# A change to a kernel

A Trainium2 kernel in raw Bass. Each change is traced through the code before it is run; then its result is given, and at the end why.

## The inputs

From the reference program:

~~~python
D_MODEL = 1024
BATCH = 1
SEQ = 256
DEPTH = 2
N_MIXERS = 2
N_META = 16
N_HEADS = 16
QK_NOPE_DIM = 64
QK_ROPE_DIM = 32
QK_HEAD_DIM = QK_NOPE_DIM + QK_ROPE_DIM
V_HEAD_DIM = 64
Q_LORA_RANK = 384
KV_LORA_RANK = 256
ROPE_THETA = 10000.0
Q_BLOCK = 128
POOL_WINDOWS = (2, 4, 8, 16)
N_POOL_GROUPS = len(POOL_WINDOWS)
POOL_GROUP_DIM = D_MODEL // N_POOL_GROUPS
D_FF = 2816
CONV_WIDTH = 3
NORM_EPS = 1e-6
N_MLA_LAYERS = len(range(0, DEPTH, N_MIXERS))
N_POOL_LAYERS = DEPTH - N_MLA_LAYERS
DEPTH_2 = 1
GLA_HEADS = 4
GLA_DK = 64
GLA_DV = 128
GLA_QK_DIM = GLA_HEADS * GLA_DK
GLA_V_DIM = GLA_HEADS * GLA_DV
GATE_RANK = 16
GATE_NORMALIZER = 16.0
CHUNK = 64
CONV_DIM = 512
IN_SPLITS = (GLA_QK_DIM, GLA_QK_DIM, GLA_V_DIM, GLA_V_DIM, GATE_RANK, CONV_DIM, CONV_DIM, CONV_DIM)
IN_DIM = sum(IN_SPLITS)
MIX_DIM = GLA_V_DIM + CONV_DIM
FFN_HIDDEN = int(math.ceil(8 * D_MODEL / 3 / 256) * 256)
PLE_DIM = 256
_drawn_inputs = setup_inputs
def setup_inputs(seed=0):
    out = dict(first_inputs(seed))
    for name, value in second_inputs(seed + 1).items():
        if name != "x":
            out[name + "_2"] = value
    return out
def setup_inputs(seed=0):
    import zlib
    import numpy as np
    out = dict(_drawn_inputs(seed))
    spreads = {}
    factors = {'ffn_conv_b': 4.541, 'b_gate_2': 7.221, 'gn_g_2': 7.096, 'ln2_g_2': 3.187, 'ln3_g_2': 8.0}
    for name, (base, spread) in spreads.items():
        noise = np.random.default_rng([zlib.crc32(name.encode()), seed]).standard_normal(out[name].shape)
        drawn = base * np.exp(spread * noise) if base else spread * noise
        out[name] = __import__('jax').numpy.asarray(drawn.astype(out[name].dtype))
    for name, factor in factors.items():
        out[name] = (out[name] * factor).astype(out[name].dtype)
    return out
~~~

## The kernel

This version passes the check below. Parts that the changes do not touch are left out, as marked.

~~~python
from contextlib import ExitStack
import numpy as np
import concourse.bass as bass
from concourse import mybir
F32 = mybir.dt.float32
F32R = mybir.dt.float32r
BF16 = mybir.dt.bfloat16
I32 = mybir.dt.int32
# ... lines 9 to 15 stand in the diff
DC = D // P
META, SEQ = 16, 256
T1 = META + SEQ
HISTORY = 2
FF = 2816
FC = FF // P
NH, NOPE, ROPE, VD = 16, 64, 32, 64
QR, KVR = 384, 256
QC, KC = QR // P, KVR // P
TQ = 96
QT = [(0, 96), (96, 96), (192, 80)]
TILES = [(0, P), (P, P), (2 * P, T1 - 2 * P)]
TT = QT
WIN_COLS = [min(t0 + n + 15, T1) - t0 for t0, n in TT]
# ... lines 30 to 32 left out
SCALE = float(NOPE + ROPE) ** -0.5
# ... lines 34 to 37 left out
LEVEL_ORDER = [DIAGONAL] + list(range(8))
FIRST_LEVEL = LEVEL_ORDER[0]
# ... lines 40 to 51 stand in the diff
def _place(names):
    at = 0
# ... lines 54 to 57 left out
NPAR = _place([("mix_pre0", 8), ("mix_pre1", 8), ("mix_post0", 8), ("mix_post1", 8),
               ("ffn_pre0", 8), ("ffn_pre1", 8), ("ffn_post0", 8), ("ffn_post1", 8),
               ("q_norm", QC), ("kv_norm", KC), ("pool_scale", 8),
               ("cw0", 3 * 2 * FC), ("cw1", 3 * 2 * FC), ("cb0", 2 * FC), ("cb1", 2 * FC),
# ... lines 62 to 68 stand in the diff
    ("pool", 1, 16, 2 * len(QT) + 8, "avavavvvvvvvvv"),
    ("up1", FC, 16, 2, "v"), ("down1", DC, 22, 1, "a"),
# ... lines 71 to 77 left out
FIRST_UNIT, FIRST_BLOCK, UNITS, BLOCKS = {}, {}, [], []
for _name, _units, _tiles, _blocks, _eng in STREAM:
    FIRST_UNIT[_name], FIRST_BLOCK[_name] = len(UNITS), len(BLOCKS)
    for _u in range(_units):
# ... lines 82 to 88 stand in the diff
        _eng = _engs
BY_NAME = {s[0]: s for s in STREAM}
# ... lines 91 to 97 stand in the diff
    first = n
    while first > 0 and not pool_share(first - 1):
# ... lines 100 to 105 left out
class Steps:
    def __init__(self, engine, sem, marks):
        self.engine, self.sem, self.marks = engine, sem, marks
# ... lines 109 to 116 left out
    def step(self, name=None):
        self.n += 1
        if name is not None:
            self.marks[name] = (self.engine, self.n, self.label if self.i is not None else None)
        return self.sem, 1
    def now(self):
        return self.sem, self.n if self.i is None else self.i * self.stride + self.n
def program(nc, dram, marks, final):
    ctx = ExitStack()
    with ctx:
        def sb(name, shape, dt=F32, stack=None):
            return (stack or ctx).enter_context(nc.sbuf_tensor(name, shape, dt))
        def sem(name):
            return ctx.enter_context(nc.semaphore(name))
        step_sems = {e: sem(f"{e}_steps") for e in ("vector", "scalar", "pool", "tensor")}
        def done(name, i=None):
            engine, n, loop = marks.get(name, ("scalar", 1, None))
            stride = marks.get(("stride", engine, loop), 1)
            if final and name not in marks:
                raise KeyError(name)
            if isinstance(i, tuple):
                i, n = i[0], n - i[1] * stride
            return step_sems[engine], n if i is None else i * stride + n
        products = sem("products")
# ... lines 141 to 147 stand in the diff
        p_in = sem("p_in")
        k_rope_in = sem("k_rope_in")
        q_rope_in = [sem(f"q_rope_in_{i}") for i in range(4)]
        out_written = sem("out_written")
        raw = [sb(f"raw{s}", [P, SLOT]) for s in range(2)]
        wh = [sb(f"w_high{s}", [P, SLOT], F32R) for s in range(2)]
        wl = [sb(f"w_low{s}", [P, SLOT], F32R) for s in range(2)]
        par = sb("par", [P, NPAR])
        ident = sb("ident", [P, P])
        ones = sb("ones", [P, P])
        h = sb("h", [P, DC, T1])
        m = sb("m", [P, DC, T1])
        uh = sb("u_high", [P, DC, T1], F32R)
        ul = sb("u_low", [P, DC, T1], F32R)
        acc = sb("acc", [P, 2, 3 * P])
        sq = sb("sq", [P, 2, 3 * P])
        rows = sb("r_rows", [P, T1])
        nt = sb("norm_t", [P, 8])
        eps_w = sb("eps_weights", [P, P])
        over = sb("mean_weights", [P, len(MEAN_OF)])
# ... lines 168 to 170 left out
        warm = sb("warm", [P, 1])
# ... lines 172 to 176 left out
        Q = sb("q_heads", [P, NH, T1], stack=mla)
# ... lines 178 to 183 left out
        rope = sb("rope", [P, 2, T1], stack=att)
        ropeR = sb("rope_r", [P, 2, T1], stack=att)
        rb = sb("rope_b", [P, T1], stack=att)
        kr = sb("k_rope", [P, T1], stack=att)
# ... lines 188 to 216 left out
        bank = [ctx.enter_context(nc.psum_tensor(f"bank{b}", [P, 512], F32)) for b in range(8)]
        latent_sq = [sq[:, 0, 0:T1], sq[:, 1, 0:T1]] + [m[:, c, :] for c in (5, 6, 7)]
# ... lines 219 to 223 left out
        def pcol(name, j=0, n=1):
            return par[:, bass.ds(PCOLS[name] + j, n)]
        block = ctx.enter_context(nc.Block())
        def through(n):
            return UNITS[n]["first"] + UNITS[n]["blocks"]
        def first_pieces():
            w = UNITS[0]["tiles"] * P // PIECES
            return [slice(p * w, (p + 1) * w) for p in range(PIECES)]
        @block.sync
        def _(sp):
            sp.dma_start(par[:, 0:DC], dram["par"][:, 0:DC]).then_inc(gains_in, 16)
            for p, cols in enumerate(first_pieces()):
# ... lines 236 to 241 stand in the diff
                if shared:
                    sp.wait_ge(low_parts_g, n - 1)
            def q_rope_out(q4):
                sp.wait_ge(*done(f"q rope {q4}"))
                sp.wait_ge(freed["v"], BLOCKS[FIRST_BLOCK["uqr"] + q4]["freed"])
# ... lines 247 to 250 left out
            for name, units, tiles, _, _ in STREAM:
                n0, cols, src = FIRST_UNIT[name], tiles * P, dram["w_" + name]
                if units < 8:
                    for u in range(units):
                        n = n0 + u
                        if n == 0:
                            continue
# ... lines 258 to 263 stand in the diff
                        sp.dma_start(dst, from_).then_inc(loaded[n % 2], 16)
                        if name == "uk":
                            sp.wait_ge(*done("k rope full"))
                            sp.dma_start(K[64:P, :, :], kr[64:P, :].unsqueeze(1).to_broadcast([64, NH, T1]))\
                                .then_inc(k_rope_in, 16)
                        if name == "uv":
                            q_rope_out(0)
                        if name == "wo" and u == 0:
# ... lines 272 to 278 stand in the diff
                    apart = 4 if not pool_share(n0 + 2) else 2 if not pool_share(n0 - 1) else 0
                    for u in range(apart):
                        slot_free(n0 + u, pool_share(n0 + u - 2))
                        sp.dma_start(raw[(n0 + u) % 2][:, 0:cols], src[u, :, :]).then_inc(loaded[(n0 + u) % 2], 16)
                    with sp.Fori(0, (units - apart) // 2) as i:
# ... lines 284 to 288 left out
                if name == "down0":
                    sp.wait_ge(*done("att out 7 low"))
                    sp.dma_start(wm[:, :, :], dram["window_means"]).then_inc(tables_in, 16)
# ... lines 292 to 317 left out
        def _(pe):
# ... lines 319 to 336 left out
            def unit(n, T, xs, chunk_ready=None, middle=None, i=None, order=None, first_low=None, between={}):
                U = UNITS[n]
# ... lines 339 to 345 left out
                for at, k in enumerate(order or range(kc)):
# ... lines 347 to 362 left out
                    for b in range(nb):
                        hi, lo = weights(n, k * nb + b)
                        if low_ready is not None:
                            last = nc.tensor.matmul(out[b], hi, xs[1][:, k, 0:T], start=False, stop=at == kc - 1)
                        else:
# ... lines 368 to 380 stand in the diff
                        rhi, rlo = operands(b, k)
                        if middle is not None and b == U["blocks"] - 1 and k == kc // 2:
                            middle()
                        last = three(bank[BLOCKS[U["first"] + b]["bank"]][:, 0:T], hi, lo, rhi, rlo,
                                     k == 0, k == kc - 1)
                    last.then_inc(products, 1)
            def norm_sums(name, after, squares, last_chunk=False, over_what=None, late=(DC - 1,)):
                n, sums = len(squares), bank[NORM_BANK]
                what = over_what or [OVER_D] * n
                pe.wait_ge(*done(*after) if isinstance(after, tuple) else done(after))
                nc.tensor.matmul(sums[:, 0:n], eps_w[:, :], ones[:, 0:n], start=True, stop=False,
                                 skip_group_check=True)
                for c, x in enumerate(squares):
                    last = nc.tensor.matmul(sums[:, c:c + 1], x, over[:, what[c]:what[c] + 1], start=False,
                                            stop=not last_chunk and c == n - 1, skip_group_check=True)
                for k in late if last_chunk else ():
                    if k == DC - 1:
                        last_sums(name, n)
                    else:
                        chunk_sums(name, n, k)
                if not last_chunk:
                    last.then_inc(*S.step(f"{name} sums"))
# ... lines 403 to 414 left out
            def norm_rows(name, outs, first=0, signal=None):
                pe.wait_ge(*done(f"{name} inverse"))
                for c, out in enumerate(outs):
                    unit_rows = ident if name in BY_SQRT else row_ident
                    last = nc.tensor.matmul(out, ny[:, first + c:first + c + 1].to_broadcast([P, P]), unit_rows[:, 0:out.shape[1]],
                                            start=True, stop=True)
                last.then_inc(*S.step(signal or f"{name} rows"))
# ... lines 422 to 426 left out
                    nc.tensor.matmul(bank[BLOCKS[b]["bank"]][:, 0:T1], wh[n % 2][:, 0:P], wh[n % 2][:, 0:T1],
                                     start=True, stop=True)
# ... lines 429 to 435 left out
                    nc.tensor.matmul(bank[BLOCKS[b]["bank"]][:, 0:P], ones[:, :], ones[:, :], start=True, stop=True)
            def token_rows(b, n, at=0):
                return [bank[b][:, at + i * P:at + min((i + 1) * P, n)] for i in range(-(-n // P))]
# ... lines 439 to 447 left out
            def squares(a, n):
                return [acc[:, a, i * P:(i + 1) * P] for i in range(-(-n // P))]
# ... lines 450 to 459 left out
            def ffn_down(l, T):
# ... lines 461 to 471 left out
                if l < 2:
                    name, n = f"fpost{l}", -(-T // P)
                    unit(n0 + DC - 2, T, (xh, xl))
                    unit(n0 + DC - 1, T, (xh, xl), None,
                         lambda: norm_sums(name, (f"{name} acc 1", (DC - 4) // 2), squares(0, T), True, late=(DC - 2,)))
# ... lines 477 to 482 stand in the diff
                p = k // 2
                if p == PIECES - 1:
# ... lines 485 to 511 stand in the diff
            blocks_in_turn(FIRST_UNIT["uk"], T1, lambda b, k: (uh[:, QC + k, :], ul[:, QC + k, :]), KC)
            def token_values(i):
                n = FIRST_UNIT["uv"]
                half, (q0, nq) = i // 3, QT[i % 3]
                b = UNITS[n]["first"] + i
                bank_free(b)
                out = bank[BLOCKS[b]["bank"]][0:nq, :]
                for k in range(KC):
# ... lines 520 to 522 left out
                    nc.tensor.matmul(out, uh[:, QC + k, toks], wl[n % 2][:, at], start=False, stop=False)
                    last = nc.tensor.matmul(out, ul[:, QC + k, toks], wh[n % 2][:, at],
                                            start=False, stop=k == KC - 1)
                last.then_inc(products, 1)
            def head_scores(g):
# ... lines 528 to 534 stand in the diff
                                                 (Y[0:80, 0:T1], Y[0:80, 192:T1], QT[2])):
                    nc.tensor.matmul(out, Q[:, g, q0:q0 + nq], K[:, g, 0:q0 + nq], start=True, stop=False,
                                     skip_group_check=True)
                    last = nc.tensor.matmul(last_keys, ident_b[0:nq, 0:nq], mask_b[0:nq, 0:nq], start=False, stop=True,
                                            skip_group_check=True)
                last.then_inc(*S.step(f"scores {g}"))
            def pair_values(pair):
# ... lines 542 to 545 left out
                for c, (k0, nk) in enumerate(QT):
                    for half in range(2):
# ... lines 548 to 552 left out
                        if c == 2:
                            last.then_inc(*S.step(f"values {g}"))
            def head_transposes(g):
# ... lines 556 to 560 left out
                for out, t, c in ((bank[4][0:96, 0:96], 0, 0), (bank[4][0:96, 96:192], 1, 0),
# ... lines 562 to 564 left out
                    src = Pp[0:nq, g % 3, at[t] + 96 * c:at[t] + 96 * c + nk]
# ... lines 566 to 572 stand in the diff
            head_scores(0)
# ... lines 574 to 652 left out
            pe.wait_ge(*done(f"a1 acc {DC - 3}"))
            nc.tensor.matmul(bank[NORM_BANK][:, 0:len(QT)], eps_w[:, :], ones[:, 0:len(QT)], start=True, stop=False,
                             skip_group_check=True)
            tile_sums(None, acc[:, 0, :])
            for c in (DC - 2, DC - 1):
                pe.wait_ge(*done(f"a1 sq {c}"))
                last = tile_sums(c, m[:, c, :], c == DC - 1)
            last.then_inc(*S.step("a1 sums"))
# ... lines 661 to 667 stand in the diff
                    pe.wait_ge(freed[BLOCKS[b]["eng"]], BLOCKS[b]["freed"])
                b = first + 2 * len(QT) + c
                bank_free(b)
                for t, (t0, nt_) in enumerate(QT):
                    last = nc.tensor.matmul(bank[BLOCKS[b]["bank"]][:, t0:t0 + WIN_COLS[t]],
# ... lines 673 to 675 left out
                last.then_inc(products, 1)
# ... lines 677 to 684 left out
            def level(l):
# ... lines 686 to 693 left out
                for pair in range(2):
                    for i in range(2):
                        if l == FAR and i:
                            continue
                        for half in range(2):
# ... lines 699 to 701 left out
                            last = nc.tensor.matmul(bank[6 + half][:, o:o + P],
# ... lines 703 to 705 left out
                last.then_inc(*S.step(f"level {l} scores"))
            n = FIRST_UNIT["gin_a"]
            T = SEQ
            us = (uh, ul)
            unit(n, T, us, high_then_low("g"))
# ... lines 711 to 717 stand in the diff
            last.then_inc(*S.step("gate logits"))
            for v in range(2):
                n = FIRST_UNIT["gin_v"] + v
                parts_ready(n)
                for t in range(2):
# ... lines 723 to 730 left out
                    last.then_inc(products, 1)
# ... lines 732 to 791 left out
        def _(act):
            S = Steps("scalar", step_sems["scalar"], marks)
            def high(n, i=None, first=None, middle=None):
                cols, U = UNITS[n]["tiles"] * P, UNITS[n]
                at = 16 * (n // 2 + 1)
                act.wait_ge(loaded[n % 2], at if i is None else 16 * i + at)
                if n >= 2:
                    at = through(n - 2)
                    act.wait_ge(products, at if i is None else i * 2 * UNITS[n - 2]["blocks"] + at)
                split = first_half(n) if first else 0
                if first:
                    nc.scalar.activation(wh[n % 2][:, 0:split], raw[n % 2][:, 0:split], ACT.Copy).then_inc(*S.step(first))
                if middle:
                    middle()
                nc.scalar.activation(wh[n % 2][:, split:cols], raw[n % 2][:, split:cols], ACT.Copy).then_inc(high_parts, 1)
            def block_done(b, i=None, stride=0):
                act.wait_ge(products, b + 1 if i is None else i * stride + (b + 1))
# ... lines 809 to 821 left out
            def rms(name, n):
                act.wait_ge(*done(f"{name} sums"))
                nc.scalar.activation(nt[:, 0:n], bank[NORM_BANK][:, 0:n], ACT.Sqrt).then_inc(*S.step(f"{name} rms"))
            def load_table(func):
                nc.scalar.activation(warm[:, :], ident[:, 0:1], func).then_inc(*S.step())
# ... lines 827 to 839 left out
            def ffn_up(l, T, conv, skip=0):
# ... lines 841 to 845 left out
                def turn(j, place, before):
                    k, i = place
                    n = n0 + (j if i is None else 2 + int(k[1]))
                    U = UNITS[n]
# ... lines 850 to 879 left out
            def ffn_down(l):
# ... lines 881 to 888 left out
                for c in range(DC - 2, DC):
                    post(f"fpost{l}", c, n0 + c, b0 + c, f"ffn_post{l}")
# ... lines 891 to 898 stand in the diff
                    act.wait_ge(pieces_in[p], 16)
                    signal = S.step(f"first high {p}")
                else:
                    act.wait_ge(loaded[0], 16)
                    signal = high_parts, 1
                nc.scalar.activation(wh[0][:, cols], raw[0][:, cols], ACT.Copy).then_inc(*signal)
# ... lines 905 to 929 stand in the diff
            def heads_out(name, dst, blocks):
                for b in blocks:
                    block_done(FIRST_BLOCK[name] + b)
                    src = bank[BLOCKS[FIRST_BLOCK[name] + b]["bank"]]
# ... lines 934 to 940 stand in the diff
            heads_out("uk", K, range(8))
            high(FIRST_UNIT["wo"])
            for s in range(NH + 4):
                if s == NH:
                    high(FIRST_UNIT["wo"] + 1)
# ... lines 946 to 1122 left out
        def _(dve):
            S = Steps("vector", step_sems["vector"], marks)
            def low(n, i=None, first=None, middle=None):
                cols, split = vector_cols(n), 0
                if first:
                    split = first_half(n)
                    dve.wait_ge(*done(first, i))
                    nc.vector.tensor_tensor(wl[n % 2][:, 0:split], raw[n % 2][:, 0:split],
                                            wh[n % 2][:, 0:split].bitcast(F32), ALU.subtract)\
                        .then_inc(*S.step(f"{first} low"))
                if middle:
                    middle()
                dve.wait_ge(high_parts, n + 1 if i is None else 2 * i + (n + 1))
                nc.vector.tensor_tensor(wl[n % 2][:, split:cols], raw[n % 2][:, split:cols],
                                        wh[n % 2][:, split:cols].bitcast(F32), ALU.subtract).then_inc(low_parts_v, 1)
            def block_done(b, i=None, stride=0):
                dve.wait_ge(products, b + 1 if i is None else i * stride + (b + 1))
# ... lines 1140 to 1178 left out
            def tiles_of(T):
                return -(-T // P)
            def keep_rows(name, T):
                dve.wait_ge(*done(f"{name} rows"))
                nc.vector.tensor_copy(rows[:, 0:T], bank[R_BANK][:, 0:T]).then_inc(*S.step())
                dve.wait_ge(*S.now())
            def scaled(out, b, sem_and_1, T, i=None, stride=0):
                block_done(b, i, stride)
                nc.vector.tensor_tensor(out, bank[BLOCKS[b]["bank"]][:, 0:T], rows[:, 0:T], ALU.mult)\
                    .then_inc(*sem_and_1)
            def freed_wait(b, i=None):
                dve.wait_ge(freed["v"], BLOCKS[b]["freed"] if i is None else 4 * i + BLOCKS[b]["freed"])
# ... lines 1191 to 1220 left out
            def ffn_up(l, T, conv, name, skip=0):
# ... lines 1222 to 1237 left out
                def turn(j, place, before):
# ... lines 1239 to 1260 left out
                    else:
                        def full():
                            freed_wait(b + 1, i)
# ... lines 1264 to 1273 left out
            def ffn_down_lows(l):
                n0 = FIRST_UNIT[f"down{l}"]
                with dve.Fori(0, (DC - 2) // 2) as i:
# ... lines 1277 to 1283 stand in the diff
            nc.vector.memset(ur[:, :, :], 0.0).then_inc(*S.step())
            nc.vector.memset(mx[:, :, :], 0.0).then_inc(*S.step())
            nc.vector.memset(sm[:, :, :], 1.0).then_inc(*S.step())
            nc.vector.memset(sq[:, :, :], 0.0).then_inc(*S.step())
            nc.vector.memset(acc[:, :, :], 0.0).then_inc(*S.step("constants"))
# ... lines 1289 to 1352 stand in the diff
                b = FIRST_BLOCK["uqr"] + q4
                block_done(b)
                for hf, signal in ((0, S.step(f"q rope {q4}")), (1, (freed["v"], 1))):
                    nc.vector.tensor_tensor(m[:, 4 * hf + q4, :], bank[BLOCKS[b]["bank"]][:, 0:T1], rope[:, hf, :],
                                            ALU.mult).then_inc(*signal)
# ... lines 1358 to 1362 left out
                nc.vector.tensor_copy(V[0:nq, t, half * 512:(half + 1) * 512], bank[BLOCKS[b]["bank"]][0:nq, :])\
# ... lines 1364 to 1414 left out
                nc.vector.tensor_scalar(pz[0:nt_, t, half * 512:(half + 1) * 512], bank[BLOCKS[b]["bank"]][0:nt_, :],
                                        nr[0:nt_, t:t + 1], None, ALU.mult).then_inc(freed["v"], 1)
# ... lines 1417 to 1419 left out
                nc.vector.tensor_scalar(m[:, c, :], bank[BLOCKS[b]["bank"]][:, 0:T1], psg[:, c:c + 1], None, ALU.mult)\
# ... lines 1421 to 1434 left out
                nc.vector.scalar_tensor_tensor(gq[:, pair * T:(pair + 1) * T], bank[BLOCKS[b + 1 + pair]["bank"]][:, 0:T],
                                               float(GDK) ** -0.5, rows[:, 0:T], ALU.mult, ALU.mult)\
# ... lines 1437 to 1458 left out
            def level_operands(l):
# ... lines 1460 to 1464 left out
                nc.vector.tensor_tensor(v(ql, 1), v(gq, 1), v(eq, 1), ALU.mult).then_inc(*S.step(f"level {l} q"))
                dve.wait_ge(*done(f"level {l} exp k"))
                nc.vector.tensor_tensor(v(kl, 0), v(gk, 0), v(ek, 0), ALU.mult).then_inc(*S.step(f"level {l} k"))
                if l < FAR:
                    nb_ = 2 * SEQ // (2 * B)
                    total = lambda side: v(pre, side)[:, :, B - 1:B].to_broadcast([P, nb_, B])
                    nc.vector.tensor_tensor(v(suf, 0), v(suf, 0), total(1), ALU.add).then_inc(*S.step())
                    dve.wait_ge(*S.now())
                    nc.vector.tensor_tensor(v(pre, 1), v(pre, 1), total(0), ALU.add)\
                        .then_inc(*S.step(f"level {l + 1} sums"))
            def level_kept(l):
# ... lines 1476 to 1482 stand in the diff
                    else:
# ... lines 1484 to 1487 left out
                dve.wait_ge(*S.now())
            def conv_in(j):
# ... lines 1490 to 1493 left out
                freed_wait(b + 1)
# ... lines 1495 to 1560 left out
                nc.vector.tensor_tensor(h[:, c, META:T1], h[:, c, META:T1], bank[BLOCKS[b]["bank"]][:, 0:T], ALU.add)\
# ... lines 1562 to 1613 left out
        def _(pool):
            S = Steps("pool", step_sems["pool"], marks)
            def low(n, i=None):
                if not pool_share(n):
                    return
                at = slice(vector_cols(n), UNITS[n]["tiles"] * P)
                pool.wait_ge(high_parts, n + 1 if i is None else 2 * i + (n + 1))
                nc.gpsimd.tensor_tensor(wl[n % 2][:, at], raw[n % 2][:, at], wh[n % 2][:, at].bitcast(F32),
                                        ALU.subtract).then_inc(low_parts_g, pool_counts(n))
# ... lines 1623 to 1625 left out
            def add_square(name, c, T, ready, a=0, k=None):
                label = c if k is None else k
                pool.wait_ge(*ready)
                if name in SQUARES_IN_M and name != "out":
                    pool.wait_ge(*done(f"{name} u low {c}"))
                pool.wait_ge(*S.now())
                step = S.step(f"{name} acc {label}")
                x = m[:, c, 0:T] if name in SQUARES_IN_M else post1_square(c) if name == "post1" else sq[:, label % 2, 0:T]
                nc.gpsimd.tensor_tensor(acc[:, a, 0:T], acc[:, a, 0:T], x, ALU.add).then_inc(*step)
# ... lines 1635 to 1642 left out
            def down(l, T):
                n0, b0, name = FIRST_UNIT[f"down{l}"], FIRST_BLOCK[f"down{l}"], f"fpost{l}"
                with pool.Fori(0, (DC - 2) // 2) as i:
                    S.enter(f"down{l}", i)
                    for k in range(2):
                        add_square(name, 2 * i + k, T, done(f"{name} sq {k}", i), k=k)
                        low(n0 + k + 2, i)
                    S.leave((DC - 2) // 2)
# ... lines 1651 to 1662 stand in the diff
                pool.wait_ge(*done(f"row inverse {g}"))
                for t, w in enumerate((96, 192, T1)):
                    nq, at = QT[t][1], (0, 96, 288)[t]
                    step = S.step(f"probs {g}")
                    nc.gpsimd.tensor_scalar(Pp[0:nq, p, at:at + w], Pp[0:nq, p, at:at + w], rc[0:nq, p, t:t + 1],
                                            None, ALU.mult).then_inc(*step)
# ... lines 1669 to 1723 left out
    kc, units = w.shape[0] // P, w.shape[1] // (nb * P)
# ... lines 1725 to 1743 left out
    cols = []
# ... lines 1745 to 1770 left out
    par = {}
# ... lines 1772 to 1775 left out
    par.update(q_norm=f("mla_q_norm")[0], kv_norm=f("mla_kv_norm")[0], pool_scale=f("pool_scale")[0],
               ln1=f("ln1_g_2")[0], ln2=f("ln2_g_2")[0], ln3=f("ln3_g_2")[0], lnf=f("lnf_g_2"),
               b_gate=f("b_gate_2")[0], conv2=f("conv_w_2")[0], gn=f("gn_g_2")[0])
# ... lines 1779 to 1783 left out
    a["rope"] = np.ascontiguousarray(np.stack([np.tile(cos, (8, 1)), np.tile(np.concatenate([-sin, sin]), (4, 1))], axis=1)
                                     .astype(np.float32))
# ... lines 1786 to 1792 left out
        for i, (t0, n) in enumerate(TT):
# ... lines 1794 to 1807 left out
        dram = {name: nc.dram_tensor(f"{name}_dram", a.shape, mybir.dt.from_np(a.dtype), kind="ExternalInput").ap()
                for name, a in arrays.items()}
# ... lines 1810 to 1814 left out
~~~

## The check

Each version is built for the chip and then run in the instruction-level simulator with its race detector on. The run must end, and the outputs must be finite and agree with the reference within bounds. A version can fail by a data race, a semaphore race, a deadlock, NaN or inf, wrong values, a read of memory that it has not written, or a refusal by the build. The simulator fills memory that was never written with NaN and refuses most reads of bytes that still belong to an earlier tile.

## Change 1, to the kernel above

~~~diff
--- before.py
+++ after.py
@@ -9,7 +9,7 @@
 ALU = mybir.AluOpType
 ACT = mybir.ActivationFunctionType
 AX = mybir.AxisListType.X
-BY_SQRT = ("c", "a1", "post0", "fpost0", "post1", "fpost1", "out")
+BY_SQRT = ("a0", "cq", "ck", "a1", "post0", "fpost0", "post1", "fpost1", "out")
 LOOPED = ("e", "fpost0", "fpost1")
 P = 128
 D = 1024
@@ -40,12 +40,15 @@
 LEVEL_BEFORE = {b: a for a, b in zip(LEVEL_ORDER, LEVEL_ORDER[1:])}
 SLOT = 24 * P
 UV_BANKS = (6, 7, 4, 5, 6, 7)
+UQN_BANKS = UK_BANKS = (5, 1, 2, 3, 4, 0, 5, 1)
+UQR_BANKS = (2, 3, 4, 0)
+BANKS = {"uv": UV_BANKS, "uk": UK_BANKS, "uqn": UQN_BANKS, "uqr": UQR_BANKS}
 WO_BANKS = ((0, 2), (1, 3), (4, 5), (0, 2))
 NORM_BANK, R_BANK = 6, 7
 GUESS, GUESS_A, GUESS_B = 0x5F1FFFF9, 0.703952253, 2.38924456
 FACTOR = -GUESS_A * 3.0 / 8.0
 PIECES = DC // 2
-SQUARES_IN_M = {"f0": T1, "a1": T1, "f1": SEQ + HISTORY, "g": SEQ, "out": SEQ}
+SQUARES_IN_M = {"a0": T1, "f0": T1, "a1": T1, "f1": SEQ + HISTORY, "g": SEQ, "out": SEQ}
 OVER_D, OVER_Q, OVER_KV, OVER_HEAD = range(4)
 MEAN_OF = (D, QR, KVR, GDV)
 PCOLS = {}
@@ -62,7 +65,7 @@
                ("ln1", 8), ("ln2", 8), ("ln3", 8), ("lnf", 8),
                ("b_gate", 2), ("conv2", 12), ("gn", 1)])
 STREAM = [
-    ("dq", 1, 24, 3, "v"), ("dkv", 1, 16, 2, "v"), ("dkr", 1, 16, 2, "v"),
+    ("dq", 1, 24, 3, "v"), ("dkv", 1, 16, 2, "v"), ("dkr", 1, 8, 1, "v"),
     ("uqn", 1, 24, 8, "a"), ("uqr", 1, 12, 4, "v"), ("uk", 1, 16, 8, "a"), ("uv", 1, 16, 6, "v"),
     ("wo", 4, 16, 2, "a"),
     ("up0", FC, 16, 2, "v"), ("down0", DC, 22, 1, "a"),
@@ -82,7 +85,7 @@
         _n, _engs = len(UNITS), _eng
         for _b in range(_blocks):
             _eng = _engs[_b % len(_engs)]
-            _bank = UV_BANKS[_b] if _name == "uv" else WO_BANKS[_u][_b] if _name == "wo" else (3 * (_n % 2) + _b) % 6
+            _bank = BANKS[_name][_b] if _name in BANKS else WO_BANKS[_u][_b] if _name == "wo" else (3 * (_n % 2) + _b) % 6
             BLOCKS.append(dict(unit=_n, eng=_eng, bank=_bank,
                                freed=1 + sum(1 for x in BLOCKS if x["eng"] == _eng)))
         UNITS.append(dict(name=_name, u=_u, tiles=_tiles, first=len(BLOCKS) - _blocks, blocks=_blocks))
@@ -91,7 +94,7 @@
 for _i, _x in enumerate(BLOCKS):
     _x["before"] = next((j for j in range(_i - 1, -1, -1) if BLOCKS[j]["bank"] == _x["bank"]), None)
 def pool_share(n):
-    return n == FIRST_UNIT["up0"] or UNITS[n]["name"] not in ("uqn", "uqr", "uk", "uv", "up0", "down0", "up1", "down1",
+    return n == FIRST_UNIT["up0"] or UNITS[n]["name"] not in ("dq", "dkv", "dkr", "uqn", "uqr", "uk", "uv", "up0", "down0", "up1", "down1",
                                                                "gin_k", "gin_v", "gin_g", "gin_c", "wout", "pproj",
                                                                "down2", "pgate")
 def pool_counts(n):
@@ -141,7 +144,7 @@
         high_parts, low_parts_v, low_parts_g = sem("high_parts"), sem("low_parts_v"), sem("low_parts_g")
         freed = {"v": sem("freed_v"), "a": sem("freed_a")}
         loaded = [sem("weights_loaded_0"), sem("weights_loaded_1")]
-        tables_in = sem("tables_in")
+        tables_in, ident_in = sem("tables_in"), sem("ident_in")
         h_in = [sem(f"h_in_{c}") for c in range(PIECES)]
         pieces_in = [sem(f"first_unit_in_{c}") for c in range(PIECES - 1)]
         gains_in = sem("first_gains_in")
@@ -236,6 +239,7 @@
                 sp.dma_start(h[:, 2 * p:2 * p + 2, :], dram["h0"][:, 2 * p:2 * p + 2, :]).then_inc(h_in[p], 16)
                 sp.dma_start(raw[0][:, cols], dram["w_dq"][0, :, cols])\
                     .then_inc(loaded[0] if p == PIECES - 1 else pieces_in[p], 16)
+            sp.dma_start(ident[:, :], dram["ident"]).then_inc(ident_in, 16)
             def slot_free(n, shared=True):
                 sp.wait_ge(high_parts, n - 1)
                 sp.wait_ge(low_parts_v, n - 1)
@@ -258,6 +262,9 @@
                         if n >= 2:
                             slot_free(n, pool_share(n - 2))
                         dst, from_ = raw[n % 2][:, 0:cols], src[u, :, :]
+                        if name == "dkr":
+                            dst = dst.rearrange("p (k c) -> p k c", c=P)
+                            from_ = from_.rearrange("p (k c) -> p k c", c=2 * P)[:, :, 64:64 + P]
                         if name == "uqr":
                             dst = dst.rearrange("p (k c) -> p k c", c=P)
                             from_ = from_.rearrange("p (k s c) -> p k s c", s=2, c=P)[:, :, 0, :]
@@ -272,7 +279,7 @@
                             for q4 in range(1, 4):
                                 q_rope_out(q4)
                         if n == 1:
-                            for dst, src_ in ((ident[:, :], dram["ident"]), (par[:, DC:NPAR], dram["par"][:, DC:NPAR]),
+                            for dst, src_ in ((par[:, DC:NPAR], dram["par"][:, DC:NPAR]),
                                               (rope[:, :, :], dram["rope"]), (cmask[:, :], dram["cmask"])):
                                 sp.dma_start(dst, src_).then_inc(tables_in, 16)
                 else:
@@ -368,13 +375,15 @@
                             last = three(out[b], hi, lo, xs[0][:, k, 0:T], xs[1][:, k, 0:T], at == 0, at == kc - 1)
                         if at == kc - 1:
                             last.then_inc(products, 1)
-            def blocks_in_turn(n, T, operands, kc, first_low=None, first=0, middle=None):
+            def blocks_in_turn(n, T, operands, kc, first_low=None, first=0, middle=None, between={}):
                 U = UNITS[n]
                 if first_low is not None:
                     pe.wait_ge(*done(first_low))
                 for b in range(U["blocks"]):
                     if b == first:
                         parts_ready(n)
+                    if b in between:
+                        between[b]()
                     bank_free(U["first"] + b)
                     for k in range(kc):
                         hi, lo = weights(n, k * U["blocks"] + b)
@@ -477,6 +486,9 @@
                     keep_busy_early(n0 + DC)
                     last_sums(name, n)
                     keep_busy(n0 + DC, 4)
+            pe.wait_ge(*done("ones"))
+            for _ in range(16):
+                nc.tensor.matmul(bank[R_BANK][:, 0:P], ones[:, :], ones[:, :], start=True, stop=True)
             pe.wait_ge(*done("constants"))
             n = FIRST_UNIT["dq"]
             def piece_ready(k):
@@ -485,27 +497,28 @@
                     parts_ready(0)
                 else:
                     pe.wait_ge(*done(f"first high {p}"))
-                    pe.wait_ge(*((low_parts_v, 1) if p == PIECES - 2 else done(f"first low {p}")))
+                    pe.wait_ge(*done(f"first low {p}"))
                 u_ready("a0")(k)
-            unit(n, T1, (uh, ul), piece_ready)
-            norm_sums("a0", f"a0 acc {DC - 2}", squares(0, T1), True)
-            unit(n + 1, T1, (uh, ul), None, lambda: norm_rows("a0", token_rows(R_BANK, T1)))
-            def latent_sums():
+            unit(n, T1, (uh, ul), piece_ready,
+                 between={DC - 1: lambda: norm_sums("a0", f"a0 acc {DC - 2}", squares(0, T1), True)})
+            pe.wait_ge(ident_in, 16)
+            norm_rows("a0", token_rows(R_BANK, T1))
+            def latent_sums(name, j, what):
+                pe.wait_ge(*done(f"latent squares {j}"))
                 sums = bank[NORM_BANK]
-                nc.tensor.matmul(sums[:, 0:6], eps_w[:, :], ones[:, 0:6], start=True, stop=False, skip_group_check=True)
-                for j, what, at in ((0, OVER_Q, 0), (QC, OVER_KV, 3)):
-                    pe.wait_ge(*done(f"latent squares {j}"))
-                    for i, (t0, nt_) in enumerate(TILES):
-                        last = nc.tensor.matmul(sums[0:nt_, at + i:at + i + 1], latent_sq[j][:, t0:t0 + nt_],
-                                                over[:, what:what + 1], start=False, stop=j == QC,
-                                                skip_group_check=True)
-                last.then_inc(*S.step("c sums"))
-            unit(n + 2, T1, (uh, ul),
-                 between={3: latent_sums, 4: lambda: norm_rows("c", token_rows(R_BANK, T1)),
-                          6: lambda: norm_rows("c", token_rows(NORM_BANK, T1, P), 3, "c rows of kv")})
+                nc.tensor.matmul(sums[:, 0:3], eps_w[:, :], ones[:, 0:3], start=True, stop=False, skip_group_check=True)
+                for i, (t0, nt_) in enumerate(TILES):
+                    last = nc.tensor.matmul(sums[0:nt_, i:i + 1], latent_sq[j][:, t0:t0 + nt_], over[:, what:what + 1],
+                                            start=False, stop=True, skip_group_check=True)
+                last.then_inc(*S.step(f"{name} sums"))
+            unit(n + 1, T1, (uh, ul), first_low="second unit low",
+                 between={5: lambda: latent_sums("cq", 0, OVER_Q), 7: lambda: norm_rows("cq", token_rows(R_BANK, T1))})
+            unit(n + 2, T1, (uh, ul))
             for k in range(QC):
                 u_ready("c")(k)
-            blocks_in_turn(FIRST_UNIT["uqn"], T1, lambda b, k: (uh[:, k, :], ul[:, k, :]), QC, "uqn first low", 4)
+            blocks_in_turn(FIRST_UNIT["uqn"], T1, lambda b, k: (uh[:, k, :], ul[:, k, :]), QC, "uqn first low", 4,
+                           between={3: lambda: latent_sums("ck", QC, OVER_KV),
+                                    6: lambda: norm_rows("ck", token_rows(NORM_BANK, T1, P))})
             blocks_in_turn(FIRST_UNIT["uqr"], T1, lambda b, k: (uh[:, k, :], ul[:, k, :]), QC)
             for k in range(QC, QC + KC):
                 u_ready("c")(k)
@@ -528,7 +541,7 @@
                 X, Y = bank[g % 2], bank[2 + g % 2]
                 if g >= 2:
                     pe.wait_ge(*done(f"exp {g - 2}"))
-                pe.wait_ge(freed["a"], BLOCKS[FIRST_BLOCK["uk"] + (5, 6, 7)[min(g, 2)]]["freed"])
+                pe.wait_ge(freed["a"], BLOCKS[FIRST_BLOCK["uk"] + (5, 7, 7)[min(g, 2)]]["freed"])
                 pe.wait_ge(q_rope_in[g // 4], 128)
                 for out, last_keys, (q0, nq) in ((X[0:96, 0:96], X[0:96, 0:96], QT[0]),
                                                  (X[0:96, 96:288], X[0:96, 192:288], QT[1]),
@@ -566,7 +579,7 @@
                     last = nc.tensor.transpose(out, src, ident[0:nq, 0:nq])
                 last.then_inc(*S.step(f"transposes {g}"))
             pe.wait_ge(k_rope_in, 16)
-            pe.wait_ge(tables_in, 64)
+            pe.wait_ge(tables_in, 48)
             pe.wait_ge(*done("bf16 mask"))
             parts_ready(FIRST_UNIT["uv"])
             token_values(0)
@@ -661,7 +674,7 @@
             for c in range(DC // 2, DC):
                 pooled(c, (len(QT) - 1,), False)
                 pooled(c, (len(QT) - 1,), True)
-            pe.wait_ge(tables_in, 80)
+            pe.wait_ge(tables_in, 64)
             for c in range(DC):
                 g, z = c // 2, first + c // 4 * len(QT)
                 for b in range(z, z + len(QT)) if c % 4 == 0 else ():
@@ -711,7 +724,7 @@
             norm_sums("g", f"g acc {DC - 2}", squares(0, T), True)
             unit(n + 1, T, us, None, lambda: norm_rows("g", token_rows(R_BANK, T)), first_low="g next low")
             pe.wait_ge(freed["v"], BLOCKS[FIRST_BLOCK["gin_a"]]["freed"])
-            pe.wait_ge(tables_in, 16 * 7)
+            pe.wait_ge(tables_in, 16 * 6)
             for pair in range(2):
                 last = nc.tensor.matmul(bank[6][:, pair * SEQ:(pair + 1) * SEQ], wgu[:, pair * P:(pair + 1) * P],
                                         glr[0:16, :], start=True, stop=True)
@@ -891,8 +904,8 @@
                     if c == DC - 1:
                         rms(f"fpost{l}", 3 if l == 0 else 2)
                     high(n0 + c + 2)
-            act.wait_ge(*done("constants"))
-            nc.scalar.activation(warm[:, :], ones[:, 0:1], ACT.Copy).then_inc(*S.step())
+            act.wait_ge(*done("ones"))
+            nc.scalar.activation(warm[:, :], ones[:, 0:1], ACT.Sqrt).then_inc(*S.step())
             act.wait_ge(gains_in, 16)
             for p, cols in enumerate(first_pieces()):
                 if p < PIECES - 1:
@@ -905,25 +918,32 @@
                 act.wait_ge(h_in[p], 16)
                 for c in range(2 * p, 2 * p + 2):
                     u_high("a0", c, T1, 0, "mix_pre0")
-            high(1)
-            act.wait_ge(tables_in, 64)
+            high(1, first="second unit")
+            rms("a0", 3)
+            act.wait_ge(tables_in, 48)
+            act.wait_ge(ident_in, 16)
             n = FIRST_UNIT["dq"]
             high(n + 2)
-            load_table(ACT.Sqrt)
-            for j in range(QC + KC):
-                b = FIRST_BLOCK["dq"] + j
-                act.wait_ge(freed["v"], BLOCKS[b]["freed"])
-                nc.scalar.activation(latent_sq[j], m[:, j, :], ACT.Square).then_inc(*S.step(f"latent sq {j}"))
+            def latent_squares(js):
+                for j in js:
+                    b = FIRST_BLOCK["dq"] + j
+                    act.wait_ge(freed["v"], BLOCKS[b]["freed"])
+                    nc.scalar.activation(latent_sq[j], m[:, j, :], ACT.Square).then_inc(*S.step(f"latent sq {j}"))
+            def latents_high(js):
+                for j in js:
+                    act.wait_ge(*done(f"latent {j}"))
+                    g = pcol("q_norm", j) if j < QC else pcol("kv_norm", j - QC)
+                    nc.scalar.activation(uh[:, j, :], m[:, j, :], ACT.Copy, scale=g).then_inc(*S.step(f"c u high {j}"))
+            latent_squares(range(QC))
+            rms("cq", 3)
             act.wait_ge(loaded[(n + 3) % 2], 16 * ((n + 3) // 2 + 1))
             act.wait_ge(products, through(n + 1))
             uqn_high, uqn_raw = (first_blocks(t[(n + 3) % 2], QC, 4) for t in (wh, raw))
             nc.scalar.activation(uqn_high[0], uqn_raw[0], ACT.Copy).then_inc(*S.step("uqn first high"))
-            rms("c", 6)
+            act.wait_ge(products, through(n + 2))
+            latents_high(range(QC))
             nc.scalar.activation(uqn_high[1], uqn_raw[1], ACT.Copy).then_inc(high_parts, 1)
-            for j in range(QC + KC):
-                act.wait_ge(*done(f"latent {j}"))
-                g = pcol("q_norm", j) if j < QC else pcol("kv_norm", j - QC)
-                nc.scalar.activation(uh[:, j, :], m[:, j, :], ACT.Copy, scale=g).then_inc(*S.step(f"c u high {j}"))
+            latent_squares(range(QC, QC + KC))
             high(n + 4)
             nc.scalar.activation(mask_b[:, :], cmask[:, :], ACT.Copy).then_inc(*S.step())
             nc.scalar.activation(ident_b[:, :], ident[0:96, 0:96], ACT.Copy).then_inc(*S.step("bf16 mask"))
@@ -934,7 +954,10 @@
                     nc.scalar.activation(dst[0:64, 2 * b, :], src[0:64, 0:T1], ACT.Copy).then_inc(*S.step())
                     nc.scalar.activation(dst[0:64, 2 * b + 1, :], src[64:128, 0:T1], ACT.Copy)\
                         .then_inc(freed["a"], 1)
-            heads_out("uqn", Q, range(6))
+            heads_out("uqn", Q, range(3))
+            rms("ck", 3)
+            heads_out("uqn", Q, range(3, 6))
+            latents_high(range(QC, QC + KC))
             high(FIRST_UNIT["uqn"] + 2)
             heads_out("uqn", Q, range(6, 8))
             high(FIRST_UNIT["uqn"] + 3)
@@ -1277,7 +1300,7 @@
                     for k in range(2):
                         low(n0 + k + 2, i)
                 low(n0 + DC)
-            nc.vector.memset(ones[:, :], 1.0).then_inc(*S.step())
+            nc.vector.memset(ones[:, :], 1.0).then_inc(*S.step("ones"))
             nc.vector.memset(eps_w[:, :], EPS / P).then_inc(*S.step())
             for i, n in enumerate(MEAN_OF):
                 nc.vector.memset(over[:, i:i + 1], 1.0 / n).then_inc(*S.step())
@@ -1289,64 +1312,80 @@
             for p, cols in enumerate(first_pieces()):
                 if p < PIECES - 1:
                     dve.wait_ge(*done(f"first high {p}"))
-                    signal = (low_parts_v, 1) if p == PIECES - 2 else S.step(f"first low {p}")
-                    nc.vector.tensor_tensor(wl[0][:, cols], raw[0][:, cols], wh[0][:, cols].bitcast(F32),
-                                            ALU.subtract).then_inc(*signal)
+                    signal = S.step(f"first low {p}")
+                else:
+                    dve.wait_ge(high_parts, 1)
+                    signal = low_parts_v, 1
+                nc.vector.tensor_tensor(wl[0][:, cols], raw[0][:, cols], wh[0][:, cols].bitcast(F32),
+                                        ALU.subtract).then_inc(*signal)
                 for c in range(2 * p, 2 * p + 2):
                     u_low("a0", c, T1, 0, "mix_pre0")
-            low(1)
-            dve.wait_ge(tables_in, 64)
+                for c in range(2 * p, min(2 * p + 2, DC - 1)):
+                    dve.wait_ge(*done(f"a0 sq {c}"))
+                    dve.wait_ge(*S.now())
+                    nc.vector.tensor_tensor(acc[:, 0, 0:T1], acc[:, 0, 0:T1], m[:, c, :], ALU.add)\
+                        .then_inc(*S.step(f"a0 acc {c}"))
+            low(1, None, "second unit", lambda: norm("a0", tiles_of(T1)))
+            keep_rows("a0", T1)
+            def latents_in(js):
+                for j in js:
+                    scaled(m[:, j, :], FIRST_BLOCK["dq"] + j, (freed["v"], 1), T1)
+            def add_latent_squares(js):
+                for j in js:
+                    to = 0 if j < QC else QC
+                    dve.wait_ge(*done(f"latent sq {j}"))
+                    dve.wait_ge(*S.now())
+                    nc.vector.tensor_tensor(latent_sq[to], latent_sq[to], latent_sq[j], ALU.add)\
+                        .then_inc(*S.step(f"latent squares {to}"))
+            def latents_out(js, rows_ready, r):
+                dve.wait_ge(*done(rows_ready))
+                for j in (*js, None):
+                    if j is not None:
+                        nc.vector.tensor_tensor(m[:, j, :], m[:, j, :], r, ALU.mult).then_inc(*S.step(f"latent {j}"))
+                    if j != js[0]:
+                        c = js[-1] if j is None else j - 1
+                        dve.wait_ge(*done(f"c u high {c}"))
+                        g = pcol("q_norm", c) if c < QC else pcol("kv_norm", c - QC)
+                        nc.vector.scalar_tensor_tensor(ul[:, c, :], m[:, c, :], g, uh[:, c, :].bitcast(F32),
+                                                       ALU.mult, ALU.subtract).then_inc(*S.step(f"c u low {c}"))
+            latents_in(range(QC))
+            low(2)
+            dve.wait_ge(tables_in, 48)
+            dve.wait_ge(ident_in, 16)
             nc.vector.tensor_scalar(row_ident[:, :], ident[:, :], FACTOR, None, ALU.mult).then_inc(*S.step())
-            norm("a0", tiles_of(T1))
-            low(2)
-            keep_rows("a0", T1)
-            for j in range(QC + KC):
-                scaled(m[:, j, :], FIRST_BLOCK["dq"] + j, (freed["v"], 1), T1)
-            for j in (1, 2, QC + 1):
-                to = 0 if j < QC else QC
-                dve.wait_ge(*done(f"latent sq {j}"))
-                dve.wait_ge(*S.now())
-                nc.vector.tensor_tensor(latent_sq[to], latent_sq[to], latent_sq[j], ALU.add)\
-                    .then_inc(*S.step(f"latent squares {to}"))
+            add_latent_squares((1, 2))
             nc.vector.tensor_tensor(psg[:, :], pcol("pool_scale", 0, 8), pcol("mix_post1", 0, 8), ALU.mult)\
                 .then_inc(*S.step("pool gains"))
-            for dst, of, at in ((0, 0, 64), (1, 1, 64), (0, 1, 96)):
+            for of, at in ((0, 0), (1, 32), (1, 64)):
                 rows_of = slice(at, at + 32)
-                nc.vector.tensor_tensor(ropeR[rows_of, dst, :], rope[rows_of, of, :], rows[rows_of, :], ALU.mult)\
+                nc.vector.tensor_tensor(ropeR[rows_of, 0, :], rope[rows_of, of, :], rows[rows_of, :], ALU.mult)\
                     .then_inc(*S.step())
-            nc.vector.scalar_tensor_tensor(ropeR[96:P, 1, :], rope[96:P, 0, :], -1.0, rows[96:P, :], ALU.mult, ALU.mult)\
+            nc.vector.scalar_tensor_tensor(ropeR[96:P, 0, :], rope[96:P, 0, :], -1.0, rows[96:P, :], ALU.mult, ALU.mult)\
                 .then_inc(*S.step())
-            norm("c", 6)
+            norm("cq", 3)
             n = FIRST_UNIT["uqn"]
             uqn_low, uqn_raw, uqn_high = (first_blocks(t[n % 2], QC, 4) for t in (wl, raw, wh))
             dve.wait_ge(*done("uqn first high"))
             nc.vector.tensor_tensor(uqn_low[0], uqn_raw[0], uqn_high[0].bitcast(F32), ALU.subtract)\
                 .then_inc(*S.step("uqn first low"))
-            dve.wait_ge(*done("c rows"))
-            for j in range(QC + KC + 1):
-                if j == QC:
-                    dve.wait_ge(*done("c rows of kv"))
-                if j < QC + KC:
-                    r = bank[R_BANK][:, 0:T1] if j < QC else bank[NORM_BANK][:, P:P + T1]
-                    nc.vector.tensor_tensor(m[:, j, :], m[:, j, :], r, ALU.mult).then_inc(*S.step(f"latent {j}"))
-                if j >= 1:
-                    c = j - 1
-                    dve.wait_ge(*done(f"c u high {c}"))
-                    g = pcol("q_norm", c) if c < QC else pcol("kv_norm", c - QC)
-                    nc.vector.scalar_tensor_tensor(ul[:, c, :], m[:, c, :], g, uh[:, c, :].bitcast(F32),
-                                                   ALU.mult, ALU.subtract).then_inc(*S.step(f"c u low {c}"))
+            latents_out(range(QC), "cq rows", bank[R_BANK][:, 0:T1])
+            latents_in(range(QC, QC + KC))
+            b = FIRST_BLOCK["dkr"]
+            dve.wait_ge(*S.now())
+            block_done(b)
+            src = bank[BLOCKS[b]["bank"]]
+            nc.vector.tensor_tensor(rb[64:P, :], src[0:64, 0:T1], ropeR[0:64, 0, :], ALU.mult).then_inc(*S.step())
+            nc.vector.tensor_tensor(kr[64:P, :], src[64:P, 0:T1], ropeR[64:P, 0, :], ALU.mult).then_inc(freed["v"], 1)
             dve.wait_ge(high_parts, n + 1)
             nc.vector.tensor_tensor(uqn_low[1], uqn_raw[1], uqn_high[1].bitcast(F32), ALU.subtract)\
                 .then_inc(low_parts_v, 1)
-            b = FIRST_BLOCK["dkr"]
-            dve.wait_ge(*S.now())
-            for hf, dst in ((0, kr), (1, rb)):
-                block_done(b + hf)
-                nc.vector.tensor_tensor(dst[64:P, :], bank[BLOCKS[b + hf]["bank"]][64:P, 0:T1], ropeR[64:P, hf, :],
-                                        ALU.mult).then_inc(freed["v"], 1)
-            freed_wait(b + 1)
+            add_latent_squares((QC + 1,))
+            freed_wait(b)
             nc.vector.tensor_tensor(kr[64:P, :], kr[64:P, :], rb[64:P, :], ALU.add).then_inc(*S.step("k rope full"))
             low(4)
+            norm("ck", 3)
+            latents_out(range(QC, QC + KC), "ck rows", bank[NORM_BANK][:, P:P + T1])
+            dve.wait_ge(*S.now())
             for q4 in range(4):
                 if q4 == 1:
                     low(5)
@@ -1476,7 +1515,7 @@
                 dve.wait_ge(*done(f"level {l} scores"))
                 if l == DIAGONAL:
                     dve.wait_ge(*S.now())
-                    dve.wait_ge(tables_in, 16 * 7)
+                    dve.wait_ge(tables_in, 16 * 6)
                 for half in range(2):
                     if l == FAR:
                         nc.vector.tensor_copy(S01[:, half, :], bank[6 + half][:, 0:2 * P]).then_inc(*S.step(f"level {l} kept {half}"))
@@ -1651,12 +1690,7 @@
                 for c in range(DC - 2, DC):
                     low(n0 + c + 2)
             pool.wait_ge(*done("constants"))
-            for c in range(DC - 1):
-                add_square("a0", c, T1, done(f"a0 sq {c}"))
-            low(0)
-            low(1)
             clear("a0")
-            low(2)
             low(FIRST_UNIT["wo"])
             for g in range(NH):
                 p = g % 3
~~~

### Trace

1. Hunks in order.
 - `BY_SQRT` gains "a0", "cq", "ck".
 - Bank tables are given for uqn, uk and uqr; `SQUARES_IN_M` gains "a0".
 - dkr becomes 8 tiles and 1 block. dq, dkv and dkr leave `pool_share`.
 - `ident` gets its own semaphore, so `tables_in` totals fall by 16. The dkr DMA takes 128 of every 256 columns.
 - `blocks_in_turn` gains `between`. PE gets 16 warm-up matmuls, early a0 sums, and separate cq and ck sums and rows.
 - `head_scores` waits on uk (5, 7, 7).
 - ACT, DVE and Pool are reordered: DVE takes over the a0 accumulation, `ropeR` uses plane 0 only, and k rope comes from one bank.

2. Table counts. n == 1 now loads par, rope and cmask, 48. `window_means` makes 64, and the waits of 112 become 96; 80 becomes 64. Each printed wait falls by 16. The ident readers wait `ident_in` 16: PE before `norm_rows("a0")`, ACT before `high(n + 2)`, DVE before `row_ident`. Closed for the printed lines.

3. Part counts, units 0 to 4. `high_parts`: last piece 1, `high(1)` 2, `high(2)` 3, `uqn_high[1]` 4, `high(4)` 5. `low_parts_v`: last piece 1, `low(1)` 2, `low(2)` 3, uqn second half 4, `low(4)` 5. Pieces 0 to 2 signal "first low p", and PE waits that name; the last piece goes through `parts_ready(0)`. The order agrees with `slot_free`'s n - 1.

4. Pool. Its first shared unit is now wo, n = 7; `pool_counts` walks `first` back to 0. Its return line is left out. Before, dkr was shared and the walk for wo stopped at 3 by the same loop, so a count of the skipped units gives 8, which `slot_free(9)` needs. SP passes `pool_share(n - 2)`, false for units 0 to 6, so no earlier wait on `low_parts_g` starves.

5. a0 squares. Do they read unwritten m? `add_square` shows that names in `SQUARES_IN_M` have squares in `m[:, c, 0:T]`; f0 has T1 too. DVE waits `done(f"a0 sq {c}")` before adding, and `S.now()` covers acc's memset and the previous add. The body of `u_high` is left out. c runs 0 to 6 (`min(2 * p + 2, DC - 1)`), and `late` covers 7. PE waits "a0 acc 6"; acc columns 272 to 383 hold the "constants" zeros, which PE also waits for.

6. Cycle around a0? PE at k = 7 of dq waits acc 6, which needs ACT's highs and DVE's lows only. ACT then runs `high(1)` and `rms("a0", 3)`. DVE's `low(1, None, "second unit", ...)` does the first half, then norm a0, then the second half. PE's dkv starts on "second unit low", the name that `low` marks, after `norm_rows("a0")`, which needs only the inverse. No cycle.

7. ACT no longer waits "constants". It reads `ones` after "ones". Its first write to sq is latent sq 0, after `freed["v"]` from `latents_in`, which DVE issues after the sq memset and after keep_rows. The overwritten m5, m6 and m7 were read by the DVE adds and PE's a0 sums, both before the a0 rows. Closed by `act.wait_ge(freed["v"], ...)`.

8. cq path. PE at k = 5 of dkv waits "latent squares 0". DVE reaches it through `latents_in(range(QC))` (dq products 1 to 3), `low(2)` (ACT `high(2)`, needing products 3) and latent sq 1 and 2. Nothing there needs dkv complete. ACT's `rms("cq", 3)` precedes its wait for `through(n + 1)`, so PE's `norm_rows("cq")` at k = 7 gets its inverse. Bank 6 is rewritten for cq only after ACT's squares, which follow `rms("a0", 3)`; nt and ny are likewise past their readers.

9. uh and ul. `latents_high(range(QC))` writes uh 0 to 2 while dkr reads uh? `act.wait_ge(products, through(n + 2))` stands before it. ul follows "c u high". dkr needs only `low(2)` and bank 0 (dq block 0 freed, v = 1), so the wait ends.

10. ck path. uqn blocks 0 to 2 use banks 5, 1, 2; `between[3]` waits "latent squares 3". DVE reaches that after `latents_out` of q, dkv's scaling, dkr and `uqn_low[1]`; the last needs ACT's high 4, issued before `latent_squares(range(QC, QC + KC))`. ACT then needs `high(4)`, `heads_out` of uqn blocks 0 to 2 and `rms("ck", 3)`. Block 3 needs bank 3 (v 4), block 4 bank 4 (v 5), block 5 bank 0 (v 6, from dkr), all before `norm("ck", 3)` on DVE. PE waits for ck's inverse before block 6, after blocks 0 to 5, so `heads_out(3..5)` can run. ck rows end at column 400 of 512. Bank 6's next writer, uv block 0, comes after u_ready of c 3 and 4, so after DVE's reads.

11. Bank tables. uqr (2, 3, 4, 0) follows uqn 2 to 5. uk (5, 1, 2, 3, 4, 0, 5, 1) follows uqn 6, 7, uqr 0 to 3, then uk 0 and 1. uv's banks 4 and 5 follow uk 4 and 6 through `before`. Head 0 uses banks 0 and 2 (uk 5, 2): waiting for 5 is enough. Head 1 uses 1 and 3 (uk 7, 3): 7. Later heads 7. `high(5)` waits all uqn products; blocks 6 and 7 need only uqn 0 and 1 freed. Closed.

12. k rope values. The old code: rows 64–95 are A·cos + B·(−sin, sin); rows 96–127 are A·(−sin, sin) − B·cos. New: `rb[64:P]` takes PSUM rows 0–63 (columns 64–127, old A rows) times cos and (−sin, sin); `kr[64:P]` takes rows 64–127 times (−sin, sin) and −cos. The sum agrees if columns 128–191 equal the old 192–255. The packing is left out. `rope` is tiled over all 128 partitions, so rows 0 and 32 hold the same tables as 64 and 96. Whether the weight columns are tiled as well is the one open value question; uqr's `s=2` view shows that packing need not follow STREAM's tile count.

13. Legality and order there. Each multiply has one PSUM and one SBUF input starting on equal partitions, with output at 64; the two-SBUF `ropeR` products start in equal quadrants, as the Trainium skill's Vector page asks. `freed_wait(b)` waits only for kr's increment, while rb was written just before: that page warns that a same-engine read-after-write needs a semaphore, but kr's completion is that semaphore for a later instruction, and the skill's PSUM page calls the VectorE queue strict FIFO. `heads_out` relies on the same kind of order with its final increment. `ropeR` is covered by `dve.wait_ge(*S.now())`.

14. m before uqr. DVE writes m 0 to 7. ACT's reads of m 3 and 4 end at "c u high", which DVE waits; PE's read of m6 precedes ck rms; `S.now()` precedes the loop. Closed.

15. Weighing. No cycle, race or miscounted wait was found. The riskiest new access is the dkr column slice with its swapped halves: the printed factors close it algebraically, and the unseen packing remains. For ordering, the riskiest is uh's early overwrite, closed by the wait on `through(n + 2)`. The forecast is a pass.

Verdict before the run: it passes the check (chance of passing: 79 in 100).

### Result

The version passed the check.

## Why change 1 passed

A near version failed with a data race:

~~~text
RaceCondition: Single-core race (core 0)
WRITE(m) without proper synchronization with prior op READ(m) which is DVE instruction #67, but this WRITE is only synchronized with DVE instructions through #65.
[cut]
~~~

From that version to this one:

~~~diff
--- before.py
+++ after.py
@@ -1386,4 +1386,5 @@
             norm("ck", 3)
             latents_out(range(QC, QC + KC), "ck rows", bank[NORM_BANK][:, P:P + T1])
+            dve.wait_ge(*S.now())
             for q4 in range(4):
                 if q4 == 1:
~~~

The easiest place to break was `m` under the q-rope loop. The change moves the kv latents late: `latents_out(range(QC, QC + KC), "ck rows", ...)` now stands directly before the loop. Its DVE instructions run in the order latent 3, latent 4, `c u low 3`, `c u low 4`. The last two read `m[:, 3, :]` and `m[:, 4, :]`. The loop at `q4` = 0 then writes `m[:, 4 * hf + q4, :]`, chunks 0 and 4.

The added `dve.wait_ge(*S.now())` waits for the step of `c u low 4`, so the read ends before the write. Without it the near version failed with "WRITE(m)" against "READ(m) which is DVE instruction #67", synchronized only through #65. Likely #65 is latent 4, whose completion returns through ACT's `c u high 4`, and #67 is `c u low 4`. `block_done(b)` gives no later order, because PE issues uqr before `u_ready` of chunks 3 and 4.

Before the change, the latent loop preceded the `dve.wait_ge(*S.now())` at dkr, which protected this pair. The rule, that DVE program order alone does not order this read and write, comes from the message. The skill pages call the VectorE queue strict FIFO and report stale same-engine read-after-write, but not this write-after-read. Its effect on a chip was not run.

The trace in hindsight. Step 14 decided it with "`S.now()` precedes the loop", but it listed ACT's and PE's reads and missed the DVE reads of chunks 3 and 4 that the line guards; step 15 ranked other accesses riskier.

Step 6, "needs ACT's highs and DVE's lows only", is false: the chain that ends in `a0 acc 6` also waits for `a0 sq 0` to `a0 sq 6` and holds seven DVE adds. Step 6, `norm_rows("a0")` "needs only the inverse", is false: `pe.wait_ge(ident_in, 16)` stands before it. Step 11, "blocks 6 and 7 need only uqn 0 and 1 freed", is false: `between` runs `norm_rows("ck", ...)`, which waits "ck inverse", before block 6.

The pass settles the doubts over the dkr column packing and, for the checker, the `rb` order. Steps 4, 5 and 12 rested partly on left-out lines.

To carry over. When a change moves a block of same-engine reads to just before a loop that overwrites the buffer, check that a semaphore wait covers the last of those reads, because a wait that returns through another engine may cover only an earlier instruction.
